# A change to a kernel

A Trainium2 kernel in raw Bass. Each change is traced through the code before it is run; then its result is given, and at the end why.

## The inputs

From the reference program:

~~~python
D_MODEL = 1024
BATCH = 1
SEQ = 512
DEPTH = 2
N_A_LAYERS = DEPTH // 2
N_B_LAYERS = DEPTH - N_A_LAYERS
HEAD_DIM = 128
GDN_HEADS = 6
GDN_WIDTH = GDN_HEADS * HEAD_DIM
CONV_WIDTH = 4
CHUNK = 64
FOX_HEADS = 6
FOX_WIDTH = FOX_HEADS * HEAD_DIM
Q_BLOCK = 128
MEM_LEN = 256
MEM_HEADS = 4
MEM_HEAD_DIM = 64
MEM_WIDTH = MEM_HEADS * MEM_HEAD_DIM
MIX_WIDTH = GDN_WIDTH + MEM_WIDTH
A_IN_WIDTH = 4 * GDN_WIDTH + 2 * GDN_HEADS + MEM_WIDTH
B_IN_WIDTH = FOX_WIDTH + MEM_WIDTH
KV_WIDTH = 2 * FOX_WIDTH + FOX_HEADS
FFN_HIDDEN = 2816
EPS = 1e-6
NEG_INF = -1e30
kernel_name = "yoco_gdn_fox_macaron_memory"
~~~

The reference program's inputs, by name, type and shape:

~~~text
x: float32 [1, 512, 1024]
mem: float32 [1, 256, 1024]
ffn1_norm: float32 [2, 1024]
ffn1_w_gate_up: float32 [2, 1024, 5632]
ffn1_w_down: float32 [2, 2816, 1024]
mix_norm: float32 [2, 1024]
ffn2_norm: float32 [2, 1024]
ffn2_w_gate_up: float32 [2, 1024, 5632]
ffn2_w_down: float32 [2, 2816, 1024]
gdn_w_in: float32 [1, 1024, 3340]
gdn_conv: float32 [1, 4, 2304]
gdn_A_log: float32 [1, 6]
gdn_dt_bias: float32 [1, 6]
gdn_out_norm: float32 [1, 128]
fox_w_in: float32 [1, 1024, 1024]
w_out: float32 [2, 1024, 1024]
mem_norm: float32 [1024]
mem_w_kv: float32 [2, 1024, 512]
kv_norm: float32 [1024]
kv_w: float32 [1024, 1542]
kv_b_f: float32 [6]
final_norm: float32 [1024]
~~~

## The kernel

This version passes the check below. Parts that the changes do not touch are left out, as marked.

~~~python
import math
from contextlib import ExitStack
import concourse.bass as bass
from concourse import mybir
F32 = mybir.dt.float32
F32R = mybir.dt.float32r
ALU = mybir.AluOpType
ACT = mybir.ActivationFunctionType
AX_X = mybir.AxisListType.X
P = 128
D_MODEL = 1024
SEQ = 512
# ... lines 13 to 18 left out
MEM_LEN = 256
# ... lines 20 to 25 left out
KT = D_MODEL // P
TT = SEQ // P
MT = MEM_LEN // P
# ... lines 29 to 36 left out
GAINS = 9 * KT + 1
# ... lines 38 to 42 left out
BLOCK = 32
BLOCKS = P // BLOCK
HEAD_PAIRS = HEADS // 2
CHUNKS = SEQ // CHUNK
SOLVES = HEAD_PAIRS * CHUNKS
SETS = ((0, 1), (2,))
# ... lines 49 to 54 stand in the diff
MEM_SCORES_BESIDE = 12
def fox_block(n):
    return n // TT, TT - 1 - n % TT
def first_up_unit(n):
    return n + sum(m < n for m in MEM_AFTER)
def unit_plan(phases):
    first_unit, first_group, sizes = {}, {}, []
    group = 0
    for name in phases:
        kind = name.rstrip("0123456789")
        first_unit[name], first_group[name] = len(sizes), group
        if kind == "up":
            extra = len(MEM_AFTER) if name == "up0" else 0
# ... lines 68 to 85 left out
def build_trunk(nc, mem, x, ffn1_norm, ffn1_gu, ffn1_down, mix_norm, ffn2_norm, ffn2_gu, ffn2_down,
# ... lines 87 to 93 left out
    sums_before, feeds_before = {}, {}
    for name in phases:
        if name in gain_after:
            feeds_before[name] = len(feeds_before)
            if name != "kv0":
                sums_before[name] = len(sums_before)
    last_update = phases[-2]
    gain_after[last_update] = G_FINAL
    fed_by = {"up0": "xtr0", "gdnin0": "down0", "up1": "wout0", "kv0": "down1", "up2": "kv0",
              "foxin0": "down2", "up3": "wout1"}
    with ExitStack() as ctx:
        def sem(name):
            return ctx.enter_context(nc.semaphore(name))
        base = (nc.sbuf_base + 63) // 64 * 64
# ... lines 108 to 115 left out
        def place(name, shape, dtype=F32, at=None):
            where = cursor[0] if at is None else at
            t = nc.alloc_sbuf_tensor_at(name, shape, dtype, offset=where)
            if at is None:
                cursor[0] += words(shape)
            assert where + words(shape) <= nc.sbuf_usable_end
            return t
# ... lines 123 to 131 left out
        ident = place("ident", [P, P])
        ones = place("ones", [P, P])
        gains = place("gains", [P, GAINS])
        conv_w = place("conv_w", [P, CONV * 3 * HEADS])
        eps = place("eps", [P, 2])
        small = place("small", [P, 8])
        rstd = place("rstd", [P, SEQ])
# ... lines 139 to 141 left out
        mem_k = place("mem_k", [P, DEPTH, MT, MEM_LEN])
        mem_v = place("mem_v", [P, DEPTH, MT, MEM_WIDTH])
        pair_at = cursor[0]
        PAIR_BYTES = 8224
        gate_up = place("gate_up", [P, 2, 2, SEQ])
        cursor[0] = pair_at + PAIR_BYTES
# ... lines 148 to 154 left out
        x_hi = place("x_hi", [P, KT, SEQ], F32R)
        x_lo = place("x_lo", [P, KT, SEQ], F32R)
        h_at, H_BYTES = cursor[0], 2 * NP * SEQ * 4
        hid_hi = place("hid_hi", [P, NP, SEQ], F32R)
        hid_lo = place("hid_lo", [P, NP, SEQ], F32R)
        x_tok = place("x_tok", [P, TT, D_MODEL], at=h_at)
        lo_at = h_at + H_BYTES // 2
# ... lines 162 to 167 stand in the diff
        mem_t = mem_a.put("mem_t", [P, KT, MEM_LEN])
        mem_vt = mem_a.put("mem_vt", [P, DEPTH, MT, MEM_LEN])
        xm_hi = mem_b.put("xm_hi", [P, KT, MEM_LEN], F32R)
        xm_lo = mem_b.put("xm_lo", [P, KT, MEM_LEN], F32R)
        rstd_mem = mem_b.put("rstd_mem", [P, MEM_LEN])
        mem_sum = mem_b.put("mem_sum", [P, MEM_LEN])
        mem_sq = mem_b.put("mem_sq", [P, 2, MEM_LEN])
# ... lines 175 to 189 left out
        m_stat = mixer.put("m_stat", [P, 2, 4, TT])
# ... lines 191 to 201 left out
        conv_in = place("conv_in", [P, 2, CONV - 1 + SEQ], at=pair_at)
        mp = [place(f"mp{e}", [P, TT, MEM_LEN], at=pair_at + 4096 * e) for e in range(2)]
# ... lines 204 to 215 left out
        core = Region(x_at, X_BYTES)
# ... lines 217 to 227 left out
        FOX_DEEP = 6
# ... lines 229 to 237 left out
        fv = fox.put("fv", [P, TT, WIDTH])
# ... lines 239 to 241 left out
        c_cols = fox.put("c_cols", [P, TT, 8])
        f_stat = fox.put("f_stat", [P, FOX_DEEP, 4])
        fm_stat = fox.put("fm_stat", [P, 2, 4, TT])
# ... lines 245 to 254 left out
        kv_out = [place(f"kv_out{b}", [P, 2, SEQ], at=pair_at + 4096 * b) for b in range(2)]
        end = Region(x_at, X_BYTES)
        y_t = end.put("y_t", [P, KT, SEQ])
        y_tok = end.put("y_tok", [P, TT, D_MODEL])
        ps = ctx.enter_context(nc.psum_tensor("ps", [P, 8, SEQ], F32))
        CONSTS = 2
# ... lines 261 to 287 left out
        x_in = [sem(f"x_in{i}") for i in range(KT // 2)]
        consts = sem("consts")
        dve_consts = sem("dve_consts")
# ... lines 291 to 302 stand in the diff
        sq_ready, sum_zero, sum_ready = sem("sq_ready"), sem("sum_zero"), sem("sum_ready")
        sum_done = sem("sum_done")
        rms_ready, rstd_ready = sem("rms_ready"), sem("rstd_ready")
# ... lines 306 to 367 left out
        def _(sp):
# ... lines 369 to 386 left out
            for name in phases:
                kind, idx = name[:-1], int(name[-1])
                u = first_unit[name]
                if kind == "xtr":
                    first_w = raw[0][:].rearrange("p (k g n) -> p k g n", k=KT, g=2)
                    half = KT // 2
                    def load_x(i):
                        cols = slice(2 * i * P, (2 * i + 2) * P)
                        sp.dma_start(x_tok[:, :, cols], x_rows[:, :, cols]).then_inc(x_in[i], 16)
# ... lines 396 to 481 left out
                elif kind == "final":
                    for t in range(TT):
                        sp.wait_ge((y_ready, y_ready_odd)[t % 2], t // 2 + 1)
                        sp.dma_start(out_rows[:, t, :], y_tok[:, t, :]).then_inc(out_done, 16)
                    sp.wait_ge(out_done, 16 * TT)
        @block.tensor
        def _(pe):
# ... lines 489 to 523 left out
            def down_tile(u0, g0, hid_wait=None, i=0):
                for half in range(2):
# ... lines 526 to 531 left out
                    for c in range(HALF):
                        n = half * HALF + c
                        last = split_products(ps[:, bank_of(g0), :], w_hi[s][:, c * P:(c + 1) * P],
                                              w_lo[s][:, c * P:(c + 1) * P], hid_hi[:, n, :],
                                              hid_lo[:, n, :], n == 0, n == NP - 1)
                    last.then_inc(unit_done, 1)
            def spread_sum(name, tokens=SEQ):
                pe.wait_ge(sum_ready, KT * (sums_before[name] + 1))
                nc.tensor.matmul(ps[:, 4, 0:tokens], ones[:], square_sum[:, 0:tokens],
                                 start=True, stop=True).then_inc(sum_done, 1)
            def mem_scores(idx, t, qm):
                for i in range(TT):
                    for e in range(2):
                        r0 = MEM_HEAD * e
                        last = nc.tensor.matmul(
                            ps[:, 4 + 2 * e + i // 2, (i % 2) * MEM_LEN:(i % 2 + 1) * MEM_LEN],
                            qm[r0:r0 + MEM_HEAD, t, i * P:(i + 1) * P],
                            mem_k[r0:r0 + MEM_HEAD, idx, t, :], start=True, stop=True)
                        if i == TT - 1:
                            last.then_inc(ma_score, 1)
            def mem_turn(idx, t, e):
                pe.wait_ge(ma_norm, MEM_HEADS * idx + 2 * t + e + 1)
                for st in range(MT):
                    for i in range(TT):
                        last = nc.tensor.transpose(ps[:, 4 + 2 * e + st, i * P:(i + 1) * P],
                                                   mp[e][:, i, st * P:(st + 1) * P], ident[:])
# ... lines 558 to 567 left out
            for name in phases:
                kind, idx = name[:-1], int(name[-1])
                u, g = first_unit[name], first_group[name]
                if kind == "xtr":
                    def turn_x(c):
                        if c >= KT:
                            return
# ... lines 575 to 600 stand in the diff
                            nc.tensor.transpose(ps[:, 7, 0:4 * 18], conv_rows[0:72, :],
                                                ident[0:72, 0:72]).then_inc(table_tr, 1)
                        else:
                            unit(u + nu, g + nu, x_hi, x_lo)
                        if n in MEM_TOKENS_AFTER:
                            if n == MEM_TOKENS_AFTER[0]:
                                pe.wait_ge(mem_in, 16)
# ... lines 608 to 618 stand in the diff
                                             start=True, stop=True).then_inc(mem_sum_done, 1)
                        if n in MEM_AFTER:
                            if n == MEM_AFTER[0]:
                                pe.wait_ge(xm_ready, KT)
                            unit(u + nu + 1, g + nu + 1, xm_hi, xm_lo, tokens=MEM_LEN)
                        if n == MEM_VALUES_AFTER:
                            pe.wait_ge(evac, g + nu)
                            for l in range(DEPTH):
                                for t in range(MT):
                                    for c in range(MT):
                                        last = nc.tensor.transpose(
                                            ps[:, 6 + l, (t * MT + c) * P:(t * MT + c + 1) * P],
                                            mem_vt[:, l, c, t * P:(t + 1) * P], ident[:])
                                last.then_inc(mem_v_turned, 1)
                    nu = first_up_unit(HEAD_UNITS)
                    with pe.Fori(0, (NP - HEAD_UNITS) // 2) as i:
                        for j in range(2):
                            unit(u + nu + j, g + nu + j, x_hi, x_lo, i)
                elif kind == "up":
                    unit(u, g, x_hi, x_lo, feed=KT * feeds_before[fed_by[name]])
                    if fed_by[name] != "kv0":
                        spread_sum(fed_by[name])
                    unit(u + 1, g + 1, x_hi, x_lo)
                    with pe.Fori(0, NP // 2 - 1) as i:
                        for j in range(2):
                            unit(u + 2 + j, g + 2 + j, x_hi, x_lo, i)
# ... lines 645 to 650 left out
                elif kind == "gdnin":
                    bz, by = bank_of(g + Z_UNITS[0]), bank_of(g + QM_UNIT)
                    def turn_gates():
                        pe.wait_ge(row_d, 7)
                        for n in range(CHUNKS):
                            for e in range(2):
                                at = (n % 4) * P
                                last = nc.tensor.matmul(ps[own(e), 4 + n // 4, at:at + 3 * ROW_B],
                                                        gate_rows[:, chunk_cols(n)], ident[:, 0:3 * ROW_B],
# ... lines 660 to 869 left out
                elif name == "wout0":
                    def mix_column(n, c, first, last):
                        hi, lo = gdn_mixed(c)
                        s = slot(u + n)
                        for o in range(2):
                            at = c * 2 * P + o * P
                            done = split_products(ps[:, bank_of(g + n) + o, :], w_hi[s][:, at:at + P],
                                                  w_lo[s][:, at:at + P], hi, lo, first, last)
                        if last:
                            done.then_inc(unit_done, 1)
# ... lines 880 to 896 left out
                elif name == "wout1":
# ... lines 898 to 944 left out
                    for n in (2, 3):
                        pe.wait_ge(lo_ready, u + n + 1)
                        bank_free(g + n)
                        for c in range(KT):
                            for o in range(2):
                                done = column(n, c, o, first=c == 0, last=c == KT - 1)
                        done.then_inc(unit_done, 1)
# ... lines 952 to 958 left out
                elif kind == "foxin":
                    b0, b1 = bank_of(g), bank_of(g + 1)
                    def turn_columns():
                        pe.wait_ge(rms_ready, sums_before["down2"] + 1)
# ... lines 963 to 1035 left out
                    unit(u, g, x_hi, x_lo, feed=KT * feeds_before[fed_by[name]])
                    spread_sum(fed_by[name])
                    for n in range(1, 4):
                        s, bank = slot(u + n), (b0, b1, b0, b0)[n]
                        pe.wait_ge(lo_ready, u + n + 1)
                        for o in range(2):
# ... lines 1042 to 1049 left out
                            for c in range(KT):
                                at = c * 2 * P + o * P
                                last = split_products(ps[:, bank + o, :], w_hi[s][:, at:at + P],
                                                      w_lo[s][:, at:at + P], x_hi[:, c, :], x_lo[:, c, :],
# ... lines 1054 to 1057 left out
                elif kind == "final":
                    for c in range(KT):
                        pe.wait_ge(y_gained, c + 1)
                        if c >= 2:
                            pe.wait_ge(y_moved, c - 1)
                        for t in range(TT):
                            last = nc.tensor.transpose(ps[:, 6 + c % 2, t * P:(t + 1) * P],
                                                       y_t[:, c, t * P:(t + 1) * P], ident[:])
                        last.then_inc(y_turned, 1)
                    pe.wait_ge(sum_ready, KT * (sums_before[last_update] + 1))
                    for t in range(TT):
                        last = nc.tensor.matmul(ps[:, 4, t:t + 1], square_sum[:, t * P:(t + 1) * P],
                                                ones[:, 0:1], start=True, stop=True)
                    last.then_inc(sum_done, 1)
        @block.scalar
        def _(act):
# ... lines 1074 to 1086 left out
                    if u >= 2:
                        act.wait_ge(unit_done, u - 1 + 2 * i)
                    nc.scalar.activation(w_hi[s][:, 0:n], raw[s][:, 0:n], ACT.Copy).then_inc(hi_ready, 1)
            def feed_hi(dst, src, gain):
                nc.scalar.activation(dst, src, ACT.Copy, scale=gain).then_inc(x_hi_ready, 1)
            def square_free(name, c, i=0):
                done = KT * sums_before[name] + c
                if done >= 2:
                    act.wait_ge(sum_ready, done - 1 + 2 * i)
            def square(name, b, c, src, tokens=SEQ, looped=False):
                if not looped:
                    square_free(name, c)
                nc.scalar.activation(gate_up[:, b, 0, 0:tokens], src, ACT.Square).then_inc(sq_ready, 1)
            def root_mean_square(name, dst, tokens=SEQ):
                act.wait_ge(sum_done, sums_before[name] + 1)
                nc.scalar.activation(dst, ps[:, 4, 0:tokens], ACT.Sqrt, scale=1.0 / D_MODEL,
                                     bias=eps[:, 0:1]).then_inc(rms_ready, 1)
            def mem_exponentials(idx, t, e, stat):
                act.wait_ge(ma_bias, MEM_HEADS * idx + 2 * t + e + 1)
                for i in range(TT):
                    last = nc.scalar.activation(
                        mp[e][:, i, :], ps[:, 4 + 2 * e + i // 2, (i % 2) * MEM_LEN:(i % 2 + 1) * MEM_LEN],
                        ACT.Exp, scale=MEM_HEAD ** -0.5, bias=stat[:, e, 1, i:i + 1],
                        accum_out=stat[:, e, 2, i:i + 1])
# ... lines 1111 to 1116 left out
            for name in phases:
                kind, idx = name[:-1], int(name[-1])
                u, g = first_unit[name], first_group[name]
                gain = gain_after.get(name)
                if kind == "xtr":
# ... lines 1122 to 1130 left out
                    act.dma_start(small[0:HEADS, 2:3], kv_b_f.rearrange("(h o) -> h o", o=1)).then_inc(small_in, 16)
                    act.wait_ge(dve_consts, 2)
                    nc.scalar.activation(small[:, 4:5], ones[:, 0:1], ACT.Square)
# ... lines 1134 to 1154 stand in the diff
                        nc.scalar.activation(gate_up[:, j, 0, :], gate_up[:, j, 0, :],
                                             ACT.Silu).then_inc(silu_ready, 1)
                        act.wait_ge(prod_ready, n + 1 + 2 * i)
                        at = n + 2 * i
                        nc.scalar.activation(hid_hi[:, bass.ds(at, 1), :], gate_up[:, j, 0:1, :],
                                             ACT.Copy).then_inc(hid_hi_ready, 1)
                    for n in range(HEAD_UNITS):
                        nu = first_up_unit(n)
                        step(n, n % 2, nu)
                        if n in MEM_TOKENS_AFTER:
# ... lines 1165 to 1171 stand in the diff
                                    act.wait_ge(mem_sum_ready, c - 1)
                                nc.scalar.activation(mem_sq[:, c % 2, :], mem_t[:, c, :],
                                                     ACT.Square).then_inc(mem_sq_ready, 1)
                        if n == MEM_SUM_AFTER:
                            act.wait_ge(mem_sum_done, 1)
                            nc.scalar.activation(rstd_mem[:], ps[:, 5, 0:MEM_LEN], ACT.Sqrt, scale=1.0 / D_MODEL,
                                                 bias=eps[:, 0:1]).then_inc(mem_rms, 1)
# ... lines 1179 to 1186 left out
                elif kind == "up":
                    if fed_by[name] != "kv0":
                        root_mean_square(fed_by[name], rstd[:])
                    def step(n, j, i=0):
                        round_hi(u + n + 2, i)
                        act.wait_ge(evac, g + n + 1 + 2 * i)
                        nc.scalar.activation(gate_up[:, j, 0, :], gate_up[:, j, 0, :],
# ... lines 1194 to 1196 left out
                        nc.scalar.activation(hid_hi[:, bass.ds(at, 1), :], gate_up[:, j, 0:1, :],
# ... lines 1198 to 1203 left out
                elif kind == "down":
                    def step(m, j, i=0):
# ... lines 1206 to 1211 left out
                        if name != last_update:
                            feed_hi(x_hi[:, bass.ds(c, 1), :], h[:, bass.ds(c, 1), :],
                                    gains[:, bass.ds(gain + c, 1)])
                        square(name, j, m, h[:, bass.ds(c, 1), :].rearrange("p a n -> p (a n)"), looped=True)
# ... lines 1216 to 1230 left out
                elif kind == "gdnin":
# ... lines 1232 to 1250 left out
                    def square_queries(m):
                        if m == 2:
                            act.wait_ge(q_norm, 1)
                        nc.scalar.activation(q_square[m % 2][:], q[:, 2 * m:2 * m + 2, :], ACT.Square).then_inc(q_squared, 1)
                    for n in range(11):
                        if n == 0:
# ... lines 1257 to 1263 left out
                            nc.scalar.activation(t, t, ACT.Exp, scale=-1.0).then_inc(row_a, 1)
                            nc.scalar.activation(b, b, ACT.Exp, scale=-1.0).then_inc(row_a, 1)
# ... lines 1266 to 1268 left out
                            nc.scalar.activation(t, t, ACT.Ln, bias=ones[0:HEADS, 0:1]).then_inc(row_a, 1)
# ... lines 1270 to 1282 left out
                        for o in range(2):
                            tile = tiles[2 * (n - 1) + o]
                            last = nc.scalar.activation(
                                qkv[n - 1][:, o, :], conv_in[:, o, CONV - 1:], ACT.Copy,
                                scale=conv_w[:, 3 * 3 * HEADS + tile:3 * 3 * HEADS + tile + 1])
# ... lines 1288 to 1292 left out
                        if n == 4:
                            act.wait_ge(diag_ready, 3)
                            nc.scalar.activation(key_log[:], key_log[:], ACT.Ln, bias=eps[:, 0:1]).then_inc(key_log_ready, 1)
# ... lines 1296 to 1335 left out
                    def output_sums(n):
# ... lines 1337 to 1346 left out
                        for m in range(HEAD_PAIRS):
                            last = nc.scalar.activation(o_square[:, m, :], o_tok[n % 2][:, m, :], ACT.Square,
                                                        accum_out=o_sum[n % 2][:, m:m + 1])
                        last.then_inc(o_summed, 1)
                    def output_root(n):
                        act.wait_ge(o_var, n + 1)
                        nc.scalar.activation(o_rms[n % 2][:], o_rms[n % 2][:], ACT.Sqrt).then_inc(o_root, 1)
# ... lines 1354 to 1400 left out
                elif kind == "kv":
                    root_mean_square(fed_by[name], rstd[:])
                    for n in range(1 + HEADS):
# ... lines 1404 to 1408 left out
                        if n == 0:
# ... lines 1410 to 1413 left out
                            nc.scalar.activation(t, t, ACT.Exp, scale=-1.0).then_inc(f_a, 1)
                            act.wait_ge(f_a, 2)
                            nc.scalar.activation(t, t, ACT.Ln, bias=ones[0:HEADS, 0:1]).then_inc(f_a, 1)
# ... lines 1417 to 1420 left out
                elif kind == "foxin":
# ... lines 1422 to 1429 left out
                    for n in range(FOX_STEPS + 5):
                        if n < FOX_STEPS:
                            hd, i = fox_block(n)
                            act.wait_ge(f_max, n + 1)
                            nc.scalar.activation(fp[n % FOX_DEEP][:, 0:(i + 1) * P], fp[n % FOX_DEEP][:, 0:(i + 1) * P],
                                                 ACT.Exp, scale=-1.0, bias=f_stat[:, n % FOX_DEEP, 0:1],
                                                 accum_out=f_stat[:, n % FOX_DEEP, 1:2]).then_inc(f_exp, 1)
# ... lines 1437 to 1448 left out
                        if n >= 8 and n % TT == 0:
                            hd = n // TT - 2
                            act.wait_ge(f_pv, TT * (hd + 1))
                            nc.scalar.activation(fox_hi[:, hd, :], ps[:, b1 + hd % 2, :], ACT.Copy).then_inc(mix_hi, 1)
                elif kind == "final":
                    root_mean_square(last_update, small[:, 4:8], TT)
                    for t in (1, 3):
                        act.wait_ge(y_moved, KT)
                        act.wait_ge(y_scale, 1)
                        nc.scalar.activation(y_tok[:, t, :], y_tok[:, t, :], ACT.Copy,
                                             scale=small[:, 4 + t:5 + t]).then_inc(y_ready_odd, 1)
        @block.vector
        def _(dve):
# ... lines 1462 to 1475 left out
            def feed_lo(name, dst, src, gain, hi, c, i=0):
                dve.wait_ge(x_hi_ready, KT * feeds_before[name] + c + 1 + 2 * i)
                nc.vector.scalar_tensor_tensor(dst, src, gain, hi.bitcast(F32), op0=ALU.mult,
                                               op1=ALU.subtract).then_inc(x_ready, 1)
            def bank_of(g0):
                return 2 * (g0 % 2)
            def reciprocal_of_rms(name, dst):
                n = sums_before[name] + 1
                dve.wait_ge(rms_ready, n)
                nc.vector.reciprocal(dst, dst).then_inc(rstd_ready, 1)
                dve.wait_ge(rstd_ready, n)
            def scaled(dst, g0, outs, scale, tokens=SEQ, signal=None):
                src = ps[:, bank_of(g0):bank_of(g0) + outs, 0:tokens]
                by = scale.rearrange("p (o n) -> p o n", o=1).broadcast_to([P, outs, tokens])
                nc.vector.tensor_tensor(dst, src, by, ALU.mult).then_inc(evac, 1)
            nc.vector.memset(ones[:], 1.0).then_inc(dve_consts, 1)
            nc.vector.memset(eps[:, 0:1], EPS)
            nc.vector.memset(eps[:, 1:2], -0.5 * math.log(HEAD)).then_inc(dve_consts, 1)
# ... lines 1494 to 1501 left out
            def mem_normalise(idx, t, e, stat):
                n = MEM_HEADS * idx + 2 * t + e
                dve.wait_ge(ma_exp, n + 1)
                nc.vector.reciprocal(stat[:, e, 3, :], stat[:, e, 2, :]).then_inc(ma_inv, 1)
                dve.wait_ge(ma_inv, n + 1)
                nc.vector.tensor_tensor(mp[e][:], mp[e][:], over_columns(stat[:, e, 3, :], MEM_LEN),
                                        ALU.mult).then_inc(ma_norm, 1)
            for name in phases:
                kind, idx = name[:-1], int(name[-1])
                u, g = first_unit[name], first_group[name]
                gain = gain_after.get(name)
                if kind == "xtr":
                    dve.wait_ge(table_tr, 1)
# ... lines 1515 to 1538 stand in the diff
                    nc.vector.tensor_copy(conv_w[:], ps[:, 7, 0:4 * 18]).then_inc(tables, 1)
                    dve.wait_ge(tables, 3)
                    def step(n, j, nu, i=0):
                        dve.wait_ge(unit_done, u + nu + 1 + 2 * i)
                        scaled(gate_up[:, j], g + nu, 2, rstd[:])
# ... lines 1544 to 1546 left out
                        nc.vector.tensor_tensor(hid_lo[:, bass.ds(at, 1), :], gate_up[:, j, 0:1, :],
                                                hid_hi[:, bass.ds(at, 1), :].bitcast(F32),
                                                ALU.subtract).then_inc(hid_ready, 1)
                    for n in range(HEAD_UNITS):
                        nu = first_up_unit(n)
# ... lines 1552 to 1559 stand in the diff
                                                               gains[:, G_MEM + c:G_MEM + c + 1],
                                                               xm_hi[:, c, :].bitcast(F32), op0=ALU.mult,
                                                               op1=ALU.subtract).then_inc(xm_ready, 1)
                        if n == MEM_SUM_AFTER:
                            dve.wait_ge(mem_rms, 1)
                            nc.vector.reciprocal(rstd_mem[:], rstd_mem[:]).then_inc(mem_rstd, 1)
                        if n in MEM_AFTER:
# ... lines 1567 to 1570 left out
                            scaled(dst, g + nu + 1, 2, rstd_mem[:], MEM_LEN)
# ... lines 1572 to 1583 left out
                elif kind == "up":
                    if fed_by[name] != "kv0":
                        reciprocal_of_rms(fed_by[name], rstd[:])
# ... lines 1587 to 1589 left out
                    def step(n, j, i=0):
                        dve.wait_ge(unit_done, u + n + 1 + 2 * i)
                        scaled(gate_up[:, j], g + n, 2, rstd[:])
# ... lines 1593 to 1595 left out
                        nc.vector.tensor_tensor(hid_lo[:, bass.ds(at, 1), :], gate_up[:, j, 0:1, :],
# ... lines 1597 to 1603 left out
                elif kind == "down":
                    def step(m, j, i=0):
# ... lines 1606 to 1612 left out
                        if name != last_update:
# ... lines 1614 to 1626 left out
                elif kind == "gdnin":
                    reciprocal_of_rms(fed_by[name], rstd[:])
                    nc.vector.memset(conv_in[:, :, 0:CONV - 1], 0.0)
                    def gate_chain():
# ... lines 1631 to 1648 left out
                        nc.vector.reciprocal(brow, b).then_inc(row_d, 1)
# ... lines 1650 to 1823 left out
                    def output_inverse(n):
                        dve.wait_ge(o_root, n + 1)
                        nc.vector.reciprocal(o_rms[n % 2][:], o_rms[n % 2][:]).then_inc(o_inv, 1)
# ... lines 1827 to 1939 left out
                elif kind == "foxin":
# ... lines 1941 to 1958 left out
                    for n in range(FOX_STEPS + 6):
# ... lines 1960 to 1986 left out
                        if 2 <= n < FOX_STEPS + 2:
# ... lines 1988 to 1990 left out
                            nc.vector.reciprocal(f_stat[:, m % FOX_DEEP, 2:3], f_stat[:, m % FOX_DEEP, 1:2]).then_inc(f_inv, 1)
# ... lines 1992 to 1994 left out
                        if n == 26:
                            dve.wait_ge(tile_done, 3)
                            nc.vector.tensor_tensor(fq_mem[:, 0, :], ps[:, b0, :], rstd[:], ALU.mult).then_inc(tile_evac, 1)
                        if n >= 9 and n % TT == 1:
                            hd = n // TT - 2
# ... lines 2000 to 2002 left out
                elif kind == "final":
                    for c in range(KT):
                        dve.wait_ge(y_turned, c + 1)
                        nc.vector.tensor_copy(y_tok[:, :, c * P:(c + 1) * P],
                                              ps[:, 6 + c % 2, :].rearrange("p (t n) -> p t n", t=TT)).then_inc(y_moved, 1)
                    dve.wait_ge(rms_ready, sums_before[last_update] + 1)
                    nc.vector.reciprocal(small[:, 4:8], small[:, 4:8]).then_inc(y_scale, 1)
# ... lines 2010 to 2015 left out
        def _(pool):
            made = [0]
            def constant(ins):
                made[0] += 1
                ins.then_inc(consts, 1)
                pool.wait_ge(consts, made[0])
            constant(nc.gpsimd.memset(ident[:], 0.0))
            constant(nc.gpsimd.affine_select(out=ident[:], in_=ident[:], compare_op=ALU.not_equal, fill=1.0,
                                             base=0, pattern=[[-1, P]], channel_multiplier=1))
            def add_square(name, b, c, tokens=SEQ, i=0):
                done = KT * sums_before[name] + c
                pool.wait_ge(sq_ready, done + 1 + 2 * i)
                if done >= 1:
                    pool.wait_ge(sum_ready, done + 2 * i)
                nc.gpsimd.tensor_tensor(square_sum[:, 0:tokens], square_sum[:, 0:tokens],
# ... lines 2031 to 2047 stand in the diff
                                                gate_up[:, n % 2, 1, :], ALU.mult).then_inc(prod_ready, 1)
                        if n in MEM_TOKENS_AFTER:
                            for c in (2 * n - 2, 2 * n - 1):
# ... lines 2051 to 2057 left out
                    with pool.Fori(0, (NP - HEAD_UNITS) // 2) as i:
                        for j in range(2):
                            pool.wait_ge(silu_ready, HEAD_UNITS + j + 1 + 2 * i)
                            nc.gpsimd.tensor_tensor(gate_up[:, j, 0, :], gate_up[:, j, 0, :],
                                                    gate_up[:, j, 1, :], ALU.mult).then_inc(prod_ready, 1)
                elif kind == "up":
                    def step(n, j, i=0):
                        pool.wait_ge(silu_ready, NP * idx + n + 1 + 2 * i)
                        nc.gpsimd.tensor_tensor(gate_up[:, j, 0, :], gate_up[:, j, 0, :],
                                                gate_up[:, j, 1, :], ALU.mult).then_inc(prod_ready, 1)
# ... lines 2068 to 2070 left out
                elif kind == "down":
                    clear_sum(name)
                    with pool.Fori(0, KT // 2) as i:
                        for j in range(2):
                            add_square(name, j, j, i=i)
                elif kind == "gdnin":
                    pool.wait_ge(sum_done, sums_before[fed_by[name]])
# ... lines 2078 to 2093 left out
                    def substitute(js):
                        for j in js:
                            below, done = BLOCK - 1 - j, j + 1
                            shape = [BLOCKS * SOLVES, below, done]
                            tmp = tri_tmp[0:BLOCKS * SOLVES, 0:below * done].rearrange("k (i c) -> k i c", c=done)
                            by_row = m[:, j, j + 1:BLOCK].rearrange("k (i o) -> k i o", o=1).broadcast_to(shape)
                            row = m[:, j:j + 1, 0:done].broadcast_to(shape)
# ... lines 2101 to 2184 left out
~~~

## The check

Each version is built for the chip and then run in the instruction-level simulator with its race detector on. The run must end, and the outputs must be finite and agree with the reference within bounds. A version can fail by a data race, a semaphore race, a deadlock, NaN or inf, wrong values, a read of memory that it has not written, or a refusal by the build. The simulator fills memory that was never written with NaN and refuses most reads of bytes that still belong to an earlier tile.

## Change 1, to the kernel above

~~~diff
--- before.py
+++ after.py
@@ -49,6 +49,7 @@
 GDN_MIX = MT + CHUNKS
 K_UNITS, Q_UNITS, V_UNITS, QM_UNIT, Z_UNITS = (1, 2, 3), (4, 5, 6), (7, 8, 9), 10, (11, 12, 13)
 FOX_STEPS = HEADS * TT
+FILL_BEFORE, FILL_BETWEEN = 10, 6
 FOX_START = {1: (12, 0), 2: (0, 4), 3: (2, 20)}
 VALUES_BESIDE = (2, 4, 6, 8, 10, 12)
 COLUMNS_BESIDE = 5
@@ -162,6 +163,8 @@
         gain_rows = place("gain_rows", [P, P], at=lo_at)
         conv_rows = place("conv_rows", [P, P], at=lo_at + 512)
         first_rows = place("first_rows", [P, P], at=lo_at + 1024)
+        x_sums = place("x_sums", [P, TT], at=lo_at + 1536)
+        x_diag = place("x_diag", [P, SEQ], at=pair_at + 6144)
         late = HEAD_UNITS * SEQ * 4
         mem_a, mem_b = Region(h_at + late, H_BYTES // 2 - late), Region(lo_at + late, H_BYTES // 2 - late)
         mem_tok = mem_a.put("mem_tok", [P, MT, D_MODEL])
@@ -291,12 +294,12 @@
         table_tr, tables = sem("table_tr"), sem("tables")
         raw_in = [sem(f"raw_in{s}") for s in range(2)]
         first_hi, first_lo = sem("first_hi"), sem("first_lo")
-        mem_turned, mem_copied, xm_hi_ready, xm_ready = (sem(n) for n in (
-            "mem_turned", "mem_copied", "xm_hi_ready", "xm_ready"))
+        x_inverse = sem("x_inverse")
+        xm_hi_ready, xm_ready = sem("xm_hi_ready"), sem("xm_ready")
         mem_sq_ready, mem_sum_ready, mem_sum_done, mem_rms, mem_rstd = (sem(n) for n in (
             "mem_sq_ready", "mem_sum_ready", "mem_sum_done", "mem_rms", "mem_rstd"))
         mem_v_turned = sem("mem_v_turned")
-        x_turned, x_copied = sem("x_turned"), sem("x_copied")
+        cols_turned, cols_copied = sem("cols_turned"), sem("cols_copied")
         hi_ready, lo_ready = sem("hi_ready"), sem("lo_ready")
         unit_done = sem("unit_done")
         evac = sem("evac")
@@ -575,26 +578,36 @@
                         if c % 2 == 0:
                             pe.wait_ge(x_in[c // 2], 16)
                         if c >= 4:
-                            pe.wait_ge(x_copied, c - 3)
+                            pe.wait_ge(cols_copied, c - 3)
                         for t in range(TT):
                             last = nc.tensor.transpose(ps[:, 4 + c % 4, t * P:(t + 1) * P],
                                                        x_tok[:, t, c * P:(c + 1) * P], ident[:])
-                        last.then_inc(x_turned, 1)
+                        last.then_inc(cols_turned, 1)
+                    def fill(products):
+                        for _ in range(products):
+                            nc.tensor.matmul(ps[:, 3, 0:P], ones[:], ones[:], start=True, stop=True)
+                    pe.wait_ge(dve_consts, 1)
+                    fill(FILL_BEFORE)
                     pe.wait_ge(consts, CONSTS)
                     pe.wait_ge(first_gains_in, 16)
                     nc.tensor.transpose(ps[:, 2, 0:FIRST_GAINS], first_rows[0:FIRST_GAINS, :],
                                         ident[0:FIRST_GAINS, 0:FIRST_GAINS]).then_inc(table_tr, 1)
                     turn_x(0)
                     turn_x(1)
+                    fill(FILL_BETWEEN)
                 elif name == "up0":
                     for n in range(HEAD_UNITS):
                         nu = first_up_unit(n)
                         if n == 0:
                             unit(u, g, x_hi, x_lo, feed=KT * feeds_before[fed_by[name]], turn=turn_x)
-                            spread_sum(fed_by[name])
+                            pe.wait_ge(sum_ready, KT)
+                            for t in range(TT):
+                                last = nc.tensor.matmul(ps[:, 4, t * P:(t + 1) * P], ones[:],
+                                                        x_diag[:, t * P:(t + 1) * P], start=True, stop=True)
+                            last.then_inc(sum_done, 1)
                             rest = GAINS - FIRST_GAINS
                             pe.wait_ge(gains_in, 16 * 6)
-                            pe.wait_ge(x_copied, KT)
+                            pe.wait_ge(cols_copied, KT)
                             nc.tensor.transpose(ps[:, 6, 0:rest], gain_rows[0:rest, :],
                                                 ident[0:rest, 0:rest]).then_inc(table_tr, 1)
                             pe.wait_ge(conv_in_sem, 16)
@@ -608,11 +621,11 @@
                                 pe.wait_ge(tables, 3)
                             for c in (2 * n - 2, 2 * n - 1):
                                 if c >= 2:
-                                    pe.wait_ge(mem_copied, c - 1)
+                                    pe.wait_ge(cols_copied, KT + c - 1)
                                 for t in range(MT):
                                     last = nc.tensor.transpose(ps[:, 6 + c % 2, t * P:(t + 1) * P],
                                                                mem_tok[:, t, c * P:(c + 1) * P], ident[:])
-                                last.then_inc(mem_turned, 1)
+                                last.then_inc(cols_turned, 1)
                         if n == MEM_SUM_AFTER:
                             pe.wait_ge(mem_sum_ready, KT)
                             nc.tensor.matmul(ps[:, 5, 0:MEM_LEN], ones[:], mem_sum[:],
@@ -1134,21 +1147,27 @@
                     act.wait_ge(tables, 1)
                     half = FULL_UNIT // 2
                     for c in range(KT):
-                        act.wait_ge(x_copied, c + 1)
-                        feed_hi(x_hi[:, c, :], h[:, c, :], gains[:, gain + c:gain + c + 1])
+                        act.wait_ge(cols_turned, c + 1)
+                        feed_hi(x_hi[:, c, :], ps[:, 4 + c % 4, :], gains[:, gain + c:gain + c + 1])
                         if c == 0:
                             act.wait_ge(first_half_in, 32)
                             nc.scalar.activation(w_hi[0][:, 0:half], raw[0][:, 0:half], ACT.Copy).then_inc(first_hi, 1)
-                        if c == 2:
+                        if c == 3:
                             act.wait_ge(raw_in[0], weights_landed(0))
                             nc.scalar.activation(w_hi[0][:, half:], raw[0][:, half:], ACT.Copy).then_inc(hi_ready, 1)
-                        square(name, c % 2, c, h[:, c, :])
                         if c == 4:
                             act.dma_start(mem_tok[:], mem_rows).then_inc(mem_in, 16)
+                    for i in range(KT // 2):
+                        act.wait_ge(x_in[i], 16)
+                    for t in range(TT):
+                        nc.scalar.activation(gate_up[:, 0].rearrange("p g n -> p (g n)"), x_tok[:, t, :], ACT.Square,
+                                             accum_out=x_sums[:, t:t + 1]).then_inc(sq_ready, KT // TT)
+                        act.wait_ge(sq_ready, KT // TT * (t + 1))
+                    nc.scalar.activation(x_sums[:], x_sums[:], ACT.Sqrt, scale=1.0 / D_MODEL,
+                                         bias=eps[:, 0:1]).then_inc(rms_ready, 1)
                     act.wait_ge(small_in, 48)
                     round_hi(1)
                 elif name == "up0":
-                    root_mean_square(fed_by[name], rstd[:])
                     def step(n, j, nu, i=0):
                         round_hi(u + nu + 2, i)
                         act.wait_ge(evac, g + nu + 1 + 2 * i)
@@ -1165,7 +1184,7 @@
                             if n == MEM_TOKENS_AFTER[0]:
                                 act.wait_ge(tables, 3)
                             for c in (2 * n - 2, 2 * n - 1):
-                                act.wait_ge(mem_copied, c + 1)
+                                act.wait_ge(cols_copied, KT + c + 1)
                                 nc.scalar.activation(xm_hi[:, c, :], mem_t[:, c, :], ACT.Copy,
                                                      scale=gains[:, G_MEM + c:G_MEM + c + 1]).then_inc(xm_hi_ready, 1)
                                 if c >= 2:
@@ -1515,24 +1534,30 @@
                     nc.vector.tensor_copy(gains[:, 0:FIRST_GAINS], ps[:, 2, 0:FIRST_GAINS]).then_inc(tables, 1)
                     dve.wait_ge(tables, 1)
                     half = FULL_UNIT // 2
-                    for c in range(KT + 1):
-                        if c < KT:
-                            dve.wait_ge(x_turned, c + 1)
-                            nc.vector.tensor_copy(h[:, c, :], ps[:, 4 + c % 4, :]).then_inc(x_copied, 1)
-                        if c == 1:
+                    for c in range(KT):
+                        feed_lo(name, x_lo[:, c, :], ps[:, 4 + c % 4, :],
+                                gains[:, gain + c:gain + c + 1], x_hi[:, c, :], c)
+                        nc.vector.tensor_copy(h[:, c, :], ps[:, 4 + c % 4, :]).then_inc(cols_copied, 1)
+                        if c == 0:
                             dve.wait_ge(first_hi, 1)
                             nc.vector.tensor_tensor(w_lo[0][:, 0:half], raw[0][:, 0:half],
                                                     w_hi[0][:, 0:half].bitcast(F32), ALU.subtract).then_inc(first_lo, 1)
-                        if c >= 1:
-                            feed_lo(name, x_lo[:, c - 1, :], h[:, c - 1, :],
-                                    gains[:, gain + c - 1:gain + c], x_hi[:, c - 1, :], c - 1)
                         if c == 3:
                             dve.wait_ge(hi_ready, 1)
                             nc.vector.tensor_tensor(w_lo[0][:, half:], raw[0][:, half:],
                                                     w_hi[0][:, half:].bitcast(F32), ALU.subtract).then_inc(lo_ready, 1)
+                    dve.wait_ge(consts, CONSTS)
+                    dve.wait_ge(rms_ready, 1)
+                    nc.vector.reciprocal(x_sums[:], x_sums[:]).then_inc(x_inverse, 1)
+                    dve.wait_ge(x_inverse, 1)
+                    for t in range(TT):
+                        nc.vector.tensor_scalar(x_diag[:, t * P:(t + 1) * P], ident[:], x_sums[:, t:t + 1], None,
+                                                op0=ALU.mult).then_inc(sum_ready, KT // TT)
                     cut_lo(1)
                 elif name == "up0":
-                    reciprocal_of_rms(fed_by[name], rstd[:])
+                    dve.wait_ge(sum_done, 1)
+                    nc.vector.tensor_copy(rstd[:], ps[:, 4, :]).then_inc(rstd_ready, 1)
+                    dve.wait_ge(rstd_ready, 1)
                     dve.wait_ge(table_tr, 2)
                     nc.vector.tensor_copy(gains[:, FIRST_GAINS:], ps[:, 6, 0:GAINS - FIRST_GAINS]).then_inc(tables, 1)
                     dve.wait_ge(table_tr, 3)
@@ -1552,8 +1577,8 @@
                         step(n, n % 2, nu)
                         if n in MEM_TOKENS_AFTER:
                             for c in (2 * n - 2, 2 * n - 1):
-                                dve.wait_ge(mem_turned, c + 1)
-                                nc.vector.tensor_copy(mem_t[:, c, :], ps[:, 6 + c % 2, 0:MEM_LEN]).then_inc(mem_copied, 1)
+                                dve.wait_ge(cols_turned, KT + c + 1)
+                                nc.vector.tensor_copy(mem_t[:, c, :], ps[:, 6 + c % 2, 0:MEM_LEN]).then_inc(cols_copied, 1)
                             for c in (2 * n - 2, 2 * n - 1):
                                 dve.wait_ge(xm_hi_ready, c + 1)
                                 nc.vector.scalar_tensor_tensor(xm_lo[:, c, :], mem_t[:, c, :],
@@ -2031,17 +2056,12 @@
                                         gate_up[:, b, 0, 0:tokens], ALU.add).then_inc(sum_ready, 1)
             def clear_sum(name):
                 n = sums_before[name]
-                if n:
-                    pool.wait_ge(sum_done, n)
+                pool.wait_ge(sum_done, n)
                 nc.gpsimd.memset(square_sum[:], 0.0).then_inc(sum_zero, 1)
-                pool.wait_ge(sum_zero, n + 1)
+                pool.wait_ge(sum_zero, n)
             for name in phases:
                 kind, idx = name[:-1], int(name[-1])
-                if kind == "xtr":
-                    clear_sum(name)
-                    for c in range(KT):
-                        add_square(name, c % 2, c)
-                elif name == "up0":
+                if name == "up0":
                     for n in range(HEAD_UNITS):
                         pool.wait_ge(silu_ready, n + 1)
                         nc.gpsimd.tensor_tensor(gate_up[:, n % 2, 0, :], gate_up[:, n % 2, 0, :],
~~~

### Trace

1. The hunks, in order:
   - Constants `FILL_BEFORE, FILL_BETWEEN = 10, 6`.
   - Buffers `x_sums` at `lo_at + 1536` and `x_diag` at `pair_at + 6144`.
   - Semaphores: `x_inverse` is new; `x_turned`/`mem_turned` become `cols_turned`, and `x_copied`/`mem_copied` become `cols_copied`.
   - PE, xtr: renamed waits, and filler matmuls into bank 3.
   - PE, up0: the sum becomes four matmuls of `ones` by `x_diag` into bank 4. Memory token waits are offset by KT.
   - ACT, xtr: `feed_hi` reads PSUM; the column squares become four row squares of `x_tok` with `accum_out`, then a Sqrt. The up0 root is gone.
   - DVE, xtr: `feed_lo` reads PSUM, then copies to `h`; reciprocal and diagonal follow. In up0, `rstd` is copied from bank 4.
   - Pool: xtr squares are removed and `clear_sum` counts from n.

2. Bytes of the new buffers. `gain_rows`, `conv_rows` and `first_rows` take 512 B each, so they end at `lo_at + 1536`. `x_sums` is 4 fp32, bytes 1536..1551. These lie in `hid_lo[:, 0]`, which DVE writes in step 0, after its own reads of `x_sums` and after `sum_done`. `x_diag` is 2048 B at 6144..8191, exactly `gate_up[:, 1, 1, :]`. The ACT square output is `gate_up[:, 0]`, bytes 0..4095, so the two are disjoint.

3. Is `x_diag` overwritten while PE reads it? `scaled(gate_up[:, 1])` at n=1 is the first writer of those bytes. DVE passes `dve.wait_ge(sum_done, 1)` at the head of up0, and that increment sits on the last of four PE matmuls, which complete in program order. Step 0 writes `gate_up[:, 0]`, whose ACT writes precede `rms_ready` 1, already waited for by DVE. Both are ordered.

4. PSUM columns. c=0: PE transposes into bank 4, `cols_turned` 1. ACT waits for 1, reads bank 4, `x_hi_ready` 1. DVE waits for 1 inside `feed_lo`, reads bank 4, then copies it, `cols_copied` 1. c=4: PE waits `cols_copied` 1 before reusing bank 4, and that copy stands behind both the ACT read and the DVE reads. c=7: bank 7 needs `cols_copied` 4. ACT and DVE never read one bank together for the same c. While ACT reads bank 4+(c+1)%4, DVE may read bank 4+c%4, which is different. ACT cannot get four columns ahead, since PE needs the copy first.

5. Could the tighter chain deadlock? DVE at c=0 waits `first_hi`, given by ACT after `feed_hi` 0 and a DMA. DVE at c=3 waits `hi_ready` 1, given by ACT after `feed_hi` 3, which needs `cols_turned` 4. Transposes 0 to 3 need no copies. The lead at which `unit` calls `turn` is in left-out lines, but columns 0 and 1 precede the unit, and a turn of 4 needs only copy 0. After c=7 ACT waits for `x_in` loads already needed by the transposes, so `rms_ready` arrives. DVE then supplies `sum_ready` before `cut_lo(1)`, and PE asks for it after unit 0. No cycle shows.

6. Operands. `scalar_tensor_tensor` has one PSUM tensor (bank 4+c%4) and one SBUF tensor (`x_hi`), so the limit of one PSUM tensor input that the Trainium skill's "PSUM — Partial Sum Buffer" states is kept. ACT reads PSUM legally. The `tensor_scalar` operands are SBUF fp32 with a [P,1] scalar. The square output has 2*512 = 1024 elements, matching `x_tok[:, t, :]`.

7. The mathematics. `x_tok[p, t, :]` is token t*128+p, as the transposes place it. `x_sums[p, t]` becomes sqrt(sum/1024 + eps), then its reciprocal. `x_diag[p, t*128+j]` is nonzero only at p=j, so the ones product gives the reciprocal of token t*128+j on all 128 partitions. DVE copies it to `rstd`, so no second reciprocal is needed. `ident` is covered by `dve.wait_ge(consts, CONSTS)`, and `eps` by ACT's `dve_consts` 2.

8. Same-engine hazards. Each square waits `sq_ready` 2, 4, 6, 8 after itself, so the repeated output bytes and the accumulator columns are settled before the Sqrt. DVE waits `rms_ready` 1, inverts, then waits `x_inverse` 1 before use as a scalar. `rstd_ready` 1 covers the copy.

9. Is `x_tok` still intact for ACT? ACT itself writes `hid_hi`, later. `mem_tok` is loaded at c==4; at that point only turned columns up to 4 were guaranteed in the passing version too, with the others still to be read from every t row, so an overlap with 16 KiB of `x_tok` would have raced already. The value of HEAD_UNITS is left out, but it is unchanged. PE's own reads of `x_tok` are covered by ACT's wait for `cols_turned` 8.

10. Counters:
   - `sq_ready`: 4*2 = 8, the old total; down0 starts at 9.
   - `sum_ready`: 2, 4, 6, 8 from DVE. PE waits 8, then gives `sum_done` 1.
   - Pool's first `clear_sum`, for down0 with n=1, waits `sum_done` 1, so every Pool increment follows all DVE increments.
   - A later wait for 7 is met at 8.
   - `sum_zero` now becomes 1 at n=1, matching `wait_ge(sum_zero, n)`.
   - `rms_ready` 1 and `rstd_ready` 1 keep the later n=2.

11. Is an increment of 2 on a compute instruction legal? The Trainium skill's overview "Trainium Kernel Development and Optimization" lists compute semaphores as incrementing by 1, in contrast with 16 for DMA. It shows no builder refusal for 2. All waits use the resulting values consistently. This stays a residual risk; no printed line turns it into a failure.

12. Merged names. `cols_turned` is raised only by PE: 8 for x, then 8 for memory. `cols_copied` is raised only by DVE in the same order. Memory c=0: DVE waits 9, ACT waits `cols_copied` 9. c=2: PE waits `cols_copied` 9 before bank 6. c=7: PE waits 14 and DVE 16. For the gain table in bank 6, PE waits `cols_copied` 8, behind ACT's read of column 6 through `x_hi_ready`.

13. Fillers. Bank 3 receives 10 and then 6 matmuls of `ones`, after `dve_consts` 1, which the memset of `ones` gives. Nothing reads the result. DVE reads only bank 2 then, another bank. Unit 1 restarts banks 2 and 3 on the same PE queue. The sum matmuls write bank 4 after `sum_ready` 8, later than the DVE copy of column 4. Four starts on disjoint columns clear only bits.

14. Forecast. Every traced reuse has an ordering line. The riskiest new access is `x_diag` inside `gate_up`, closed by DVE's `sum_done` 1 wait. The shared `sum_ready` is closed by Pool's `sum_done` wait. What remains is the increment of 2, with nothing printed against it in the build. A pass is expected.

Verdict before the run: it passes the check (chance of passing: 84 in 100).

### Result

The version passed the check.

## Why change 1 passed

A near version failed with a data race:

~~~text
RaceCondition: Single-core race (core 0)
WRITE(gate_up_61) without proper synchronization with prior op READ(gate_up_61) which is Pool instruction #39, but this WRITE is only synchronized with Pool instructions through #37.
Prior Instruction I-9710 :  PL TensorTensor wait:S[sq_ready]>=R[Pool_tmp_9707] out=[dt.float32@square_sum_57_set:[[512, 128], [1, 512]]] in=[dt.float32@square_sum_57_set:[[512, 128], [1, 512]], dt.float32@gate_up_61_set:[[2048, 128], [1, 512]]] op=AluOpType.add  update:S[sum_ready]++1
[cut]
~~~

From that version to this one (the hunks that bear on the fault; 4 others are left out):

~~~diff
--- before.py
+++ after.py
@@ -101,5 +101,4 @@
     last_update = phases[-2]
     gain_after[last_update] = G_FINAL
-    adds_before = {name: n - 1 for name, n in sums_before.items()}
     fed_by = {"up0": "xtr0", "gdnin0": "down0", "up1": "wout0", "kv0": "down1", "up2": "kv0",
               "foxin0": "down2", "up3": "wout1"}
@@ -1105,5 +1104,5 @@
                 nc.scalar.activation(dst, src, ACT.Copy, scale=gain).then_inc(x_hi_ready, 1)
             def square_free(name, c, i=0):
-                done = KT * adds_before[name] + c
+                done = KT * sums_before[name] + c
                 if done >= 2:
                     act.wait_ge(sum_ready, done - 1 + 2 * i)
@@ -1163,6 +1162,6 @@
                     for t in range(TT):
                         nc.scalar.activation(gate_up[:, 0].rearrange("p g n -> p (g n)"), x_tok[:, t, :], ACT.Square,
-                                             accum_out=x_sums[:, t:t + 1]).then_inc(x_squared, 1)
-                        act.wait_ge(x_squared, t + 1)
+                                             accum_out=x_sums[:, t:t + 1]).then_inc(sq_ready, KT // TT)
+                        act.wait_ge(sq_ready, KT // TT * (t + 1))
                     nc.scalar.activation(x_sums[:], x_sums[:], ACT.Sqrt, scale=1.0 / D_MODEL,
                                          bias=eps[:, 0:1]).then_inc(rms_ready, 1)
@@ -1550,9 +1549,9 @@
                     dve.wait_ge(consts, CONSTS)
                     dve.wait_ge(rms_ready, 1)
-                    nc.vector.reciprocal(x_sums[:], x_sums[:]).then_inc(x_scale, 1)
-                    dve.wait_ge(x_scale, 1)
+                    nc.vector.reciprocal(x_sums[:], x_sums[:]).then_inc(x_inverse, 1)
+                    dve.wait_ge(x_inverse, 1)
                     for t in range(TT):
                         nc.vector.tensor_scalar(x_diag[:, t * P:(t + 1) * P], ident[:], x_sums[:, t:t + 1], None,
-                                                op0=ALU.mult).then_inc(x_scale, 1)
+                                                op0=ALU.mult).then_inc(sum_ready, KT // TT)
                     cut_lo(1)
                 elif name == "up0":
@@ -2050,5 +2049,5 @@
                                              base=0, pattern=[[-1, P]], channel_multiplier=1))
             def add_square(name, b, c, tokens=SEQ, i=0):
-                done = KT * adds_before[name] + c
+                done = KT * sums_before[name] + c
                 pool.wait_ge(sq_ready, done + 1 + 2 * i)
                 if done >= 1:
~~~

The easiest break is outside the new code, in down0. Its `Fori` bodies emit their waits once, from the static c of 0 or 1. `square_free` emits a wait only `if done >= 2`, and `add_square` its `sum_ready` wait only `if done >= 1`.

This version still raises `sq_ready` and `sum_ready` by `KT // TT` = 2 four times, 8 each, so down0 has `done` = 8 and 9. The ACT wait is `done - 1 + 2 * i`: 7 and 8 at i=0, then 9 and 10 at i=1. Value 9 means Pool's first add has read buffer 0, and 10 that the second has read buffer 1. The call in down0 is in left-out lines.

The near version moved those counts to `x_squared` and `x_scale` and used `adds_before` = n - 1. For down0 `done` became 0 and 1, so the ACT guard emitted no wait on any trip, although i grows. The message names a Pool add reading `gate_up_61` under a register-valued `sq_ready` wait, and a later unsynchronised write. The writer is cut; it is likely the down0 ACT square. The missing `sum_ready` wait for j=0 in `add_square` is a second loss.

The deciding rule comes from the code: a Python guard around a wait in a runtime loop decides for every trip. No chip run is shown.

The trace in hindsight. The forecast was right. Step 10 decided it: it recounts 8 on `sq_ready` and 8 on `sum_ready` and finds down0 starting at 9. It did not say that those 8 also keep `if done >= 2` true for down0's loop, the real danger beside this change; it noted only that "A later wait for 7 is met at 8".

Step 13 is false in "DVE reads only bank 2 then": the 6 fillers follow `turn_x(0)` and `turn_x(1)`, so DVE may be reading banks 4 and 5. Bank 3 stays unread all the same.

The result settles step 11's doubt: the build and simulator accept increments of 2. Steps 5 and 9 leaned partly on left-out lines, the `turn` calls and `HEAD_UNITS`.

To carry over. When a change alters how much an early phase adds to a counter shared with later runtime loops, evaluate every Python guard such as `if done >= 2` with the new base for the loop's static indices, because a guard false on the first trip removes the wait from all trips.
